# A change to a kernel

A Trainium2 kernel in Tile for eight cores. Each change is traced through the code before it is run; then its result is given, and at the end why.

## The inputs

From the reference program:

~~~python
D_MODEL = 1024
BATCH = 1
SEQ = 1024
DEPTH = 1
F32 = jnp.float32
N_META = 16
EPS = 1e-5
ROPE_THETA = 500000.0
ATT_HEADS = 8
ATT_KV_HEADS = 2
ATT_HEAD_DIM = 64
ATT_WIDTH = ATT_HEADS * ATT_HEAD_DIM
IDX_HEADS = 8
IDX_DIM = 32
IDX_SCALE = (IDX_DIM ** -0.5) * (IDX_HEADS ** -0.5)
TOPK_MAX = 256
Q_BLOCK = 128
HG_HEADS = 4
HG_DK = 128
HG_DV = 128
HG_KWIDTH = HG_HEADS * HG_DK
HG_WIDTH = HG_HEADS * HG_DV
HG_CHUNK = 64
N_EXPERTS = 32
TOP_K = 4
D_FF = 1024
SWIGLU_LIMIT = 7.0
SWIGLU_ALPHA = 1.702
MOE_BLOCK = 128
IN_SPLITS = (ATT_WIDTH, ATT_KV_HEADS * ATT_HEAD_DIM, ATT_KV_HEADS * ATT_HEAD_DIM,
             IDX_HEADS * IDX_DIM, IDX_DIM, IDX_HEADS,
             HG_KWIDTH, HG_KWIDTH, HG_WIDTH, HG_WIDTH, D_MODEL, D_MODEL)
IN_COLS = sum(IN_SPLITS)
kernel_name = "hybrid_dsa_hgrn2_moe_meta"
_drawn_inputs = setup_float32
def setup_float32(seed: int = 0) -> dict:
    key = jax.random.key(0)
    ks = jax.random.split(key, 20)
    D = D_MODEL
    def nrm(k, shape, scale):
        return jax.random.normal(k, shape, F32) * scale
    return {
        "x": nrm(ks[0], (BATCH, SEQ, D), 1.0),
        "meta_tokens": nrm(ks[1], (N_META, D), 1.0),
        "attn_norm_g": 1.0 + nrm(ks[2], (DEPTH, D), 0.01),
        "w_in": nrm(ks[3], (DEPTH, D, IN_COLS), D ** -0.5),
        "hgrn_norm_g": 1.0 + nrm(ks[4], (DEPTH, HG_WIDTH), 0.01),
        "w_up_attn": nrm(ks[5], (DEPTH, ATT_WIDTH, D), ATT_WIDTH ** -0.5),
        "w_up_hgrn": nrm(ks[6], (DEPTH, HG_WIDTH, D), HG_WIDTH ** -0.5),
        "w_out": nrm(ks[7], (DEPTH, D, D), D ** -0.5),
        "hgrn_lb_logits": nrm(ks[8], (DEPTH + 1, HG_KWIDTH), 0.5),
        "ffn_norm_g": 1.0 + nrm(ks[9], (DEPTH, D), 0.01),
        "router_w": nrm(ks[10], (DEPTH, D, N_EXPERTS), D ** -0.5),
        "router_b": nrm(ks[11], (DEPTH, N_EXPERTS), 0.01),
        "w_gate": nrm(ks[12], (DEPTH, N_EXPERTS, D, D_FF), D ** -0.5),
        "b_gate": nrm(ks[13], (DEPTH, N_EXPERTS, D_FF), 0.01),
        "w_up": nrm(ks[14], (DEPTH, N_EXPERTS, D, D_FF), D ** -0.5),
        "b_up": nrm(ks[15], (DEPTH, N_EXPERTS, D_FF), 0.01),
        "w_down": nrm(ks[16], (DEPTH, N_EXPERTS, D_FF, D), D_FF ** -0.5),
        "b_down": nrm(ks[17], (DEPTH, N_EXPERTS, D), 0.01),
        "final_norm_g": 1.0 + nrm(ks[18], (D,), 0.01),
    }
def setup_float32(seed=0):
    import zlib
    import numpy as np
    out = dict(_drawn_inputs(seed))
    spreads = {}
    factors = {'hgrn_norm_g': 2.882, 'b_gate': 8.0, 'b_up': 8.0, 'b_down': 8.0, 'final_norm_g': 5.808}
    for name, (base, spread) in spreads.items():
        noise = np.random.default_rng([zlib.crc32(name.encode()), seed]).standard_normal(out[name].shape)
        drawn = base * np.exp(spread * noise) if base else spread * noise
        out[name] = __import__('jax').numpy.asarray(drawn.astype(out[name].dtype))
    for name, factor in factors.items():
        out[name] = (out[name] * factor).astype(out[name].dtype)
    return out
def setup_inputs():
    return {k: jnp.asarray(v).astype(jnp.bfloat16) for k, v in setup_float32(0).items()}
~~~

## The kernel

This version passes the check below. Parts that the changes do not touch are left out, as marked.

~~~python
import numpy as np
import concourse.bass as bass
from concourse import mybir
from concourse.kernels.custom_comms import mesh
F32 = mybir.dt.float32
F16 = mybir.dt.float16
BF16 = mybir.dt.bfloat16
U32 = mybir.dt.uint32
U16 = mybir.dt.uint16
AF = mybir.ActivationFunctionType
ALU = mybir.AluOpType
AX = mybir.AxisListType
GROUPS = [list(range(8))]
EIGHT = ("core_a", "core_b", "hbm")
T = 128
NM = 16
NK = 1040
D = 1024
KT = 8
CAP = 192
CH = (128, CAP - 128)
NEG = -60000.0
N_BISECT = 15
N_BIS1 = 13
N_PRE = 3
W_OUT = 3
C_Q, C_K, C_V, C_IQ, C_IK, C_IW = 0, 512, 640, 768, 1024, 1056
C_HQ, C_HF, C_HI, C_HG, C_GA, C_GH = 1064, 1576, 2088, 2600, 3112, 4136
def input_shard_spec():
    return {
        "x": (None, EIGHT, None),
        "w_gate": (None, EIGHT, None, None),
        "w_up": (None, EIGHT, None, None),
        "w_down": (None, EIGHT, None, None),
        "b_gate": (None, EIGHT, None),
        "b_up": (None, EIGHT, None),
        "b_down": (None, EIGHT, None),
    }
DBG = None
def _rope_tables():
    pos = np.arange(1040, dtype=np.float32)
    def tab(d):
        rot = d // 4
        half = rot // 2
        inv = (np.float32(500000.0) ** (-np.arange(half, dtype=np.float32) * np.float32(2.0) / np.float32(rot))).astype(np.float32)
        ang = pos[:, None] * inv[None, :]
        return np.cos(ang).astype(np.float32), np.sin(ang).astype(np.float32)
    c64, s64 = tab(64)
    c32, s32 = tab(32)
    t = np.concatenate([c64, c64, -s64, s64, c32, c32, -s32, s32], axis=1)
    return np.ascontiguousarray(t.astype(np.float32))
def kernel(tc, ins, outs):
    nc = tc.nc
    V, S, G, PE, SY = nc.vector, nc.scalar, nc.gpsimd, nc.tensor, nc.sync
    out = outs[0]
    pid = nc.partition_id()
    def dbg(name, ap, dt=None):
        if DBG is None:
            return
        t = nc.dram_tensor("dbg_" + name, list(ap.shape), ap.dtype)
        SY.dma_start(out=t[tuple(slice(None) for _ in ap.shape)], in_=ap)
        DBG.append("dbg_" + name)
# ... lines 63 to 66 left out
    islot = np.tile(np.arange(256, dtype=np.float16)[None, :], (128, 1))
# ... lines 68 to 70 left out
    bm = (r[:, None] // 16 == np.arange(8)[None, :]).astype(np.float16)
    c16 = nc.inline_tensor(np.ascontiguousarray(np.concatenate([eye, lt, le, ones, islot, erep, bm], axis=1)), name="c16")
    p2 = np.tile((0.5 ** np.arange(1, N_BISECT + 1, dtype=np.float32))[None, :], (128, 1)).astype(np.float32)
    tok1 = (np.arange(8)[None, :] * 128 + r[:, None] + 1).astype(np.float32)
    pad = (1025 + r[:, None] + np.array([[0, 128]])).astype(np.float32)
    c32 = nc.inline_tensor(np.ascontiguousarray(np.concatenate([np.eye(128, dtype=np.float32), tok1, pad, np.tile(np.arange(8, dtype=np.float32)[None, :], (128, 1)), p2], axis=1)), name="c32")
    rope = nc.inline_tensor(_rope_tables(), name="rope_t")
    zall = nc.dram_tensor("zall", [1024, 1024], F16)
    ydr = [nc.dram_tensor("ydr%d" % i, [1024 + 192, 512], BF16) for i in range(2)]
    with tc.sbuf_pool(name="const", bufs=1) as cp, tc.sbuf_pool(name="keep", bufs=1) as kp, \
            tc.sbuf_pool(name="ew", bufs=N_PRE) as ew:
        C16 = cp.tile([128, 512 + 256 + 136], F16, name="C16")
        C32 = cp.tile([128, 146 + N_BISECT], F32, name="C32")
        ident, lt16, le16, ones16 = (C16[:, i * 128:(i + 1) * 128] for i in range(4))
        islot16 = C16[:, 512:768]
        ident32 = C32[:, 0:128]
        tok1c = C32[:, 128:136]
        pad2 = C32[:, 136:138]
        rank8 = C32[:, 138:146]
        pw2 = C32[:, 146:146 + N_BISECT]
# ... lines 91 to 93 left out
        def after(a, b, cls):
            tc.add_manual_dep(a.ins, b.ins.name, mybir.DependencyInfo(cls, mybir.DependencyReason.DATA), reason="order")
        def nosync(a, b):
            after(a, b, mybir.DependencyClass.NoSync)
        def bulk(out, in_, hold=None, w=W_OUT):
            d = SY.dma_start(out=out, in_=in_)
            for dep in ([hist[-w]] if len(hist) >= w else []) + ([hold] if hold is not None else []):
                after(d, dep, mybir.DependencyClass.Sync)
            hist.append(d)
        h = kp.tile([128, 1024], F32, name="h")
        esrc = []
        for e in range(4):
            for nm in ("w_gate", "w_up", "w_down"):
                esrc.append(ins[nm][0, e].rearrange("(k p) f -> p k f", p=128))
        ewt = {}
        def load_expert(i, pool, hold={}, w_out=W_OUT):
            w = ewt.get(i) or pool.tile([128, 8, 1024], BF16, name="wexp")
            for q in range(4):
                bulk(w[:, 2 * q:2 * q + 2, :], esrc[i][:, 2 * q:2 * q + 2, :], hold.get(q), w_out)
            ewt[i] = w
        bT = kp.tile([128, 120], F32, name="bT")
        with tc.sbuf_pool(name="pk", bufs=1) as pk, tc.sbuf_pool(name="wr", bufs=4) as wr, tc.sbuf_pool(name="r4", bufs=3) as r4, \
                tc.sbuf_pool(name="r2", bufs=10) as r2, tc.sbuf_pool(name="rh", bufs=6) as rh, \
                tc.psum_pool(name="ps2p", bufs=3) as ps2p, tc.psum_pool(name="ps1p", bufs=2) as ps1p:
            def ps1(shape, dt=F32):
                return ps1p.tile(shape, dt, name="ps1")
            def ps2():
                return ps2p.tile([128, 1024], F32, name="ps2")
            def f4(shape=(128, NK)):
                return r4.tile(list(shape), F32, name="f4", tag="f4")
            def t2(shape):
                return r2.tile(list(shape), F32, name="t2", tag="t2")
            def h2(shape, dt=F16):
                return rh.tile(list(shape), dt, name="h2", tag="h2")
            order = tc.manual_schedule(engines={mybir.EngineType.PE, mybir.EngineType.Activation, mybir.EngineType.DVE, mybir.EngineType.Pool, mybir.EngineType.SP})
            with order:
                xt = pk.tile([128, 1024], BF16, name="xt")
                mt = h2([16, 1024], BF16)
                qT = pk.tile([128, 4, 2, 128], F16, name="qT")
                iqT = pk.tile([128, 2, 4, 128], F16, name="iqT")
                G.memset(iqT[:], 0.0)
                G.memset(qT[:], 0.0)
                wz = pk.tile([128, 512], F16, name="wz")
                V.memset(wz[:], 0.0)
# ... lines 138 to 140 left out
                grow = pk.tile([8, 128], BF16, name="grow")
                vrow = pk.tile([120, 128], BF16, name="vrow")
                G.memset(vrow[0:8, :], 0.0)
                pidu = pk.tile([128, 1], U32, name="pidu")
                ropet = pk.tile([128, 48], F32, name="ropet")
                ropem = pk.tile([16, 48], F32, name="ropem")
                SY.dma_start(out=xt[:], in_=ins["x"][0])
                SY.dma_start(out=grow[:], in_=ins["attn_norm_g"][0].rearrange("(k p) -> k p", p=128))
                S.dma_start(out=C16[:], in_=c16[:, :])
                S.dma_start(out=mt[:], in_=ins["meta_tokens"][:, :])
                SY.dma_start(out=ropet[:], in_=rope[bass.ds(pid * 128 + 16, 128), :])
                win = ins["w_in"][0].rearrange("(k p) c -> p k c", p=128)
                def load_w(src, n, hold=None):
                    w = wr.tile([128, 8, 552], BF16, name="wa")
                    bulk(w[:, 0:4, 0:n], src[:, 0:4, :], hold)
                    bulk(w[:, 4:8, 0:n], src[:, 4:8, :])
                    return w
# ... lines 158 to 160 left out
                rwt = pk.tile([128, 8, 32], BF16, name="rwt")
                rbb = pk.tile([128, 32], BF16, name="rbb")
                hgb = pk.tile([128, 512], BF16, name="hgb")
                mhalf = cp.tile([128, 1], F32, name="mhalf")
                V.memset(mhalf[:], -0.5)
                pidf = kp.tile([128, 1], F32, name="pidf")
                pid128 = pk.tile([128, 1], F32, name="pid128")
                lbt = pk.tile([128, 4], F32, name="lbt")
                omh = pk.tile([128, 4], F32, name="omh")
                nomh = pk.tile([128, 4], F32, name="nomh")
                lbh = pk.tile([128, 4], F32, name="lbh")
                g2 = bT[:, 8:16]
                def rstd_of(src, n, sq, res, eps_n=1024.0):
                    S.activation(sq, src, AF.Square, accum_out=res)
                    op = V.tensor_scalar(res, res, 1.0 / eps_n, 1e-5, ALU.mult, ALU.add)
                    return G.tensor_tensor(res, res, mhalf[0:n, 0:1].to_broadcast([n, res.shape[1]]), ALU.pow)
                sqj = pk.tile([128, 1024], BF16, name="sqj")
                rs1 = pk.tile([128, 1], F32, name="rs1")
                rs1m = pk.tile([16, 1], F32, name="rs1m")
                xn = h2([128, 1024])
                xnm = h2([16, 1024])
                grf = pk.tile([8, 128], F16, name="grf")
# ... lines 183 to 197 left out
                g1t = pk.tile([128, 8], F32, name="g1t")
                V.tensor_copy(g1t[:], psg[:])
                xnT = pk.tile([128, 8, 144], F16, name="xnT")
# ... lines 201 to 205 left out
                for k in range(5, 8):
                    S.mul(xnT[:, k, 0:128], pt[:, k, :], g1t[:, k:k + 1])
                def proj_tok(ps, w, c0, n, meta=False):
                    cols = slice(128, 144) if meta else slice(0, 128)
                    for k in range(8):
                        PE.matmul(ps, lhsT=xnT[:, k, cols], rhs=w[:, k, c0:c0 + n], start=(k == 0), stop=(k == 7))
# ... lines 212 to 224 left out
                def rope_apply(dst, src, nh, d, tab, n, tg):
# ... lines 226 to 230 left out
                    a = pk.tile([n, nh, 2 * half], F32, name="ra" + tg)
                    b = pk.tile([n, nh, 2 * half], F32, name="rb" + tg)
# ... lines 233 to 237 left out
                kr = pk.tile([128, 2, 64], F16, name="kr")
                ii = pk.tile([128, 9, 32], F16, name="ii")
# ... lines 240 to 243 left out
                krep = pk.tile([128, 3, 128], F16, name="krep")
                V.tensor_copy(krep[:, 0:2, :].rearrange("p g (b d) -> p g b d", b=2), kr[:].unsqueeze(2).to_broadcast([128, 2, 2, 64]))
                V.tensor_copy(krep[:, 2, :].rearrange("p (b d) -> p b d", b=4), ii[:, 8:9, :].to_broadcast([128, 4, 32]))
                ksend = pk.tile([128, 512], F16, name="ksend")
# ... lines 248 to 252 left out
                gath = pk.tile([128, 8, 512], F16, name="gath")
# ... lines 254 to 273 left out
                dg = pk.tile([128, 8, 128], F16, name="dg")
                iw = pk.tile([128, 8], F32, name="iw")
                G.tensor_copy(iw[:], kvi[:, 544:552])
                G.tensor_tensor(dg[:], ident.unsqueeze(1).to_broadcast([128, 8, 128]), kvi[:, 544:552].unsqueeze(2).to_broadcast([128, 8, 128]), ALU.mult)
                scT = pk.tile([128, 4, 128], F16, name="scT")
                G.memset(scT[:], 0.0)
                zt = kp.tile([128, 1024], BF16, name="zt")
# ... lines 281 to 286 left out
                G.memset(one_r[:, :, 128:129], 0.0)
                def proj_feat(ps, w, c0, n):
                    for k in range(8):
                        PE.matmul(ps, lhsT=w[:, k, c0:c0 + 128], rhs=xnT[:, k, 0:n], start=(k == 0), stop=(k == 7))
# ... lines 291 to 293 left out
                kvm = pk.tile([16, 288], F32, name="kvm")
                S.copy(kvm[:], pmv[:])
                krm = pk.tile([16, 2, 64], F16, name="krm")
                rope_apply(krm, kvm[:, 0:128].rearrange("p (h d) -> p h d", d=64), 2, 64, ropem[:], 16, "km")
                ikm = pk.tile([16, 1, 32], F16, name="ikm")
                rope_apply(ikm, kvm[:, 256:288].rearrange("p (h d) -> p h d", d=32), 1, 32, ropem[:], 16, "im")
                krepm = pk.tile([16, 3, 128], F16, name="krepm")
# ... lines 301 to 313 left out
                kTm = pk.tile([128, 3, 16], F16, name="kTm")
                V.tensor_copy(kTm[:], pkm[:])
                vm = pk.tile([16, 128], F16, name="vm")
# ... lines 317 to 322 left out
                vrf = pk.tile([120, 128], F32, name="vrf")
# ... lines 324 to 326 left out
                mk = pk.tile([128, 8], F32, name="mk")
                V.tensor_scalar(mk[:], rank8, pidf[:], None, ALU.is_lt)
                nmk = pk.tile([128, 8], F32, name="nmk")
                V.tensor_scalar(nmk[:], mk[:], -1.0, 1.0, ALU.mult, ALU.add)
                cbias = pk.tile([128, 1024], F16, name="cbias")
                V.tensor_scalar(cbias[:], cb32[:, 0:1024], pid128[:], NEG, ALU.is_gt, ALU.mult)
                segs = ((0, 512), (512, 1024))
                def krhs(which, lo, hi):
                    return gath[:, lo // 128:hi // 128, which * 128:(which + 1) * 128]
                def kout(ps, lo, hi):
                    return ps[:, lo:hi].rearrange("p (a b) -> p a b", b=128)
                psS = ps2()
                mnx = pk.tile([128, 4], F32, name="mnx")
                mn, mx, tm1, tm2 = (mnx[:, i:i + 1] for i in range(4))
                def iqk(hh):
                    ph = ps2()
                    for lo, hi in segs:
                        PE.matmul(kout(ph, lo, hi), lhsT=iqT[:, hh // 4, hh % 4, :], rhs=krhs(2, lo, hi), start=True, stop=True)
                    return ph
# ... lines 346 to 348 left out
                for hh in range(8):
# ... lines 350 to 358 left out
                    if hh == 4:
                        rim = pk.tile([128, 8, 16], F32, name="rim")
                        S.activation(rim[:], pim[:], AF.Relu)
                        G.tensor_tensor(rim[:], rim[:], iw[:].unsqueeze(2).to_broadcast([128, 8, 16]), ALU.mult)
                        scm = pk.tile([128, 16], F32, name="scm")
# ... lines 364 to 369 left out
                    if hh == 5:
                        pvr = ps1([128, 128])
                        PE.matmul(pvr[:], lhsT=erep, rhs=vm[:], start=True, stop=True)
                        vrs = pk.tile([128, 128], F16, name="vrs")
                        S.copy(vrs[:], pvr[:])
                        vmb = pk.tile([128, 8, 64], F16, name="vmb")
# ... lines 376 to 398 left out
                wds = pk.tile([128, N_BISECT], F32, name="wds")
                V.tensor_scalar(wds[:], pw2, mx, None, ALU.mult)
                cand = pk.tile([128, N_BISECT + 1], F32, name="cand")
                cnt = pk.tile([128, N_BISECT], F32, name="cnt")
                stp = pk.tile([128, N_BISECT], F32, name="stp")
                bas = pk.tile([128, N_BISECT], F32, name="bas")
                junk = h2([128, NK], BF16)
                V.tensor_tensor(cand[:, 0:1], mn, wds[:, 0:1], ALU.add)
                def bisect(i):
                    V.tensor_scalar(junk[:], sc[:], cand[:, i:i + 1], None, ALU.is_ge, ALU.add, accum_out=cnt[:, i:i + 1])
                    nxt = min(i + 1, N_BISECT - 1)
                    V.tensor_tensor(bas[:, i:i + 1], cand[:, i:i + 1], wds[:, nxt:nxt + 1], ALU.subtract)
                    V.tensor_scalar(stp[:, i:i + 1], cnt[:, i:i + 1], 255.5, wds[:, i:i + 1], ALU.is_ge, ALU.mult)
                    V.tensor_tensor(cand[:, i + 1:i + 2], bas[:, i:i + 1], stp[:, i:i + 1], ALU.add)
# ... lines 413 to 429 left out
                vh = pk.tile([128, 512], F16, name="vh")
                vhm = pk.tile([16, 512], F16, name="vhm")
# ... lines 432 to 437 left out
                gs = pk.tile([128, 512], F16, name="gs")
                pgs = ps1([128, 512])
                proj_tok(pgs[:], w_hg, 0, 512)
                su = pk.tile([128, 520], U16, name="su")
# ... lines 442 to 455 left out
                gx = pk.tile([128, 512], F16, name="gx")
                S.activation(gx[:], pgs[:], AF.Copy, scale=0.5)
                sga = pk.tile([128, 8, 128], F16, name="sga")
                sgh = pk.tile([128, 8, 128], F16, name="sgh")
                def gate(i):
                    p = ps1([128, 4, 128])
                    for j in range(4):
                        proj_feat(p[:, j, :], w_g[i], j * 128, 128)
                    dst = sga if i >= 2 else sgh
                    q = i % 2
                    S.activation(dst[:, 4 * q:4 * q + 4, :], p[:], AF.Tanh, scale=0.5)
                kes = []
                gate(0)
                for i in range(4):
# ... lines 470 to 474 left out
                    if i == 1:
                        kdT = h2([128, 4, 128])
                        kdTm = pk.tile([16, 4, 128], F16, name="kdTm")
# ... lines 478 to 489 left out
                    if i == 3:
                        sall = pk.tile([128, 8, 520], U16, name="sall")
# ... lines 492 to 497 left out
                Stm = pk.tile([128, 4, 128], F16, name="Stm")
# ... lines 499 to 503 left out
                qe = pk.tile([128, 4, 128], F16, name="qe")
# ... lines 505 to 514 left out
                mb = h2([128, NK])
                V.tensor_scalar(mb[:], sc[:], cand[:, N_BISECT:N_BISECT + 1], -60000.0, ALU.is_lt, ALU.mult)
                dbg("sc", sc[:])
                dbg("mb", mb[:])
                dec = pk.tile([128, 7, 4], F32, name="dec")
# ... lines 520 to 523 left out
                wj = pk.tile([128, 7, 4], F32, name="wj")
# ... lines 525 to 541 left out
                def load_sq(src):
                    w = wr.tile([128, 4096], BF16, name="wa", tag="wa")
                    k = src.shape[1]
                    v = w[:].rearrange("p (k c) -> p k c", k=k)
                    bulk(v[:, 0:k // 2, :], src[:, 0:k // 2, :])
                    bulk(v[:, k // 2:k, :], src[:, k // 2:k, :])
                    return v
# ... lines 549 to 552 left out
                for i in range(3):
                    load_expert(i, ew)
                for yd in ydr:
                    for i in range(5):
                        n = 128 if i < 4 else 96
                        bulk(yd[i * 256:i * 256 + 2 * n, :].rearrange("(p a) c -> p (a c)", p=n), zt[0:n, :])
                g2b = pk.tile([128, 1024], BF16, name="g2b")
                bulk(g2b[:], ins["ffn_norm_g"][:, :].to_broadcast([128, 1024]))
                fgb = kp.tile([128, 1024], BF16, name="fgb")
                bulk(fgb[:], ins["final_norm_g"][:].unsqueeze(0).to_broadcast([128, 1024]))
                pwm4 = ps2()
                for i in range(6):
                    PE.matmul(pwm4[:, 0:512], lhsT=wz[:, 0:128], rhs=wz[:], start=True, stop=True)
# ... lines 566 to 569 left out
                lmm = pk.tile([128, 8, 16], F32, name="lmm")
                V.tensor_tensor(lmm[:], pml, mb[:, 1024:NK].unsqueeze(1).to_broadcast([128, 8, 16]), ALU.add)
                mm = pk.tile([128, 8], F32, name="mm")
                V.tensor_reduce(mm[:], lmm[:], AX.X, ALU.max)
                PE.matmul(pov[:, 0:512], lhsT=wz[:, 0:128], rhs=vmb[:].rearrange("p h d -> p (h d)"), start=True, stop=False, skip_group_check=True)
                nh = pk.tile([128, 8], F32, name="nh")
                hm = pk.tile([128, 8], F32, name="hm")
                sm = pk.tile([128, 8], F32, name="sm")
                def qk(hh):
                    ph = ps2()
                    for lo, hi in segs:
                        PE.matmul(kout(ph, lo, hi), lhsT=qT[:, hh // 2, hh % 2, :], rhs=krhs(hh // 4, lo, hi), start=True, stop=True)
                    return ph
# ... lines 583 to 585 left out
                def p_transpose(hh):
                    pp = pps_[hh] = ps1([128, 8, 128], F16)
                    for i in range(8):
                        PE.transpose(pp[:, i, :], Ps[hh][:, i * 128:(i + 1) * 128], ident)
                def p_copy(hh):
                    pT = pTs[hh] = h2([128, 8, 128])
                    if hh % 2:
                        S.copy(pT[:], pps_[hh][:])
                    else:
                        V.tensor_copy(pT[:], pps_[hh][:])
                def p_v(hh):
                    g = hh // 4
                    for i in range(8):
                        PE.matmul(pov[:, 64 * hh:64 * hh + 64], lhsT=pTs[hh][:, i, :], rhs=gath[:, i, 384 + 64 * g:384 + 64 * g + 64], start=False, stop=False, skip_group_check=True)
# ... lines 600 to 602 left out
                S16 = pk.tile([128, 4, 128], F16, name="S16")
                hr = pk.tile([128, 4], F32, name="hr")
# ... lines 605 to 607 left out
                def mix_h(q):
                    for j in range(4):
                        dt = q * 4 + j
                        for k in range(4):
                            PE.matmul(aux4[:, j, :], lhsT=wuh[:, k, dt * 128:(dt + 1) * 128], rhs=hgT[:, k, :], start=(k == 0), stop=(k == 3))
                def mix_e(q):
                    mv = mixa[:, q]
                    V.scalar_tensor_tensor(mv, sgh[:, 4 * q:4 * q + 4, :], 1.0, aux4, ALU.add, ALU.mult)
                def extra(hh):
                    if hh == 1:
                        PE.matmul(aux, lhsT=ident, rhs=Stm[:], start=True, stop=False)
                        for j in range(7):
                            PE.matmul(aux, lhsT=ident, rhs=sall[:, j, 0:512].bitcast(F16).rearrange("p (h e) -> p h e", h=4), start=False, stop=(j == 6))
# ... lines 621 to 641 left out
                for hh in range(8):
# ... lines 643 to 645 left out
                    P_ = Ps[hh] = h2([128, 1024])
# ... lines 647 to 656 left out
                nh8 = pk.tile([128, 8], F32, name="nh8")
                V.tensor_scalar(nh8[:], nh[:], 8.0, None, ALU.mult)
                V.tensor_tensor(lmm[:], lmm[:], nh8[:].unsqueeze(2).to_broadcast([128, 8, 16]), ALU.add)
                Pm = pk.tile([128, 8, 16], F16, name="Pm")
                S.activation(Pm[:], lmm[:], AF.Exp, scale=0.125)
                p_transpose(7)
                p_copy(6)
# ... lines 664 to 667 left out
                for i in range(4):
                    PE.transpose(aux16[:, i, :], hgr[:, i, :], ident)
                S.copy(hgT, aux16)
                pmT = ps1([128, 128], F16)
                PE.transpose(pmT[:], Pm[:].rearrange("p h m -> p (h m)"), ident)
                p_v(6)
                mix_h(0)
                PmT = pk.tile([128, 128], F16, name="PmT")
                S.copy(PmT[:], pmT[:])
                V.tensor_reduce(mm[:], Pm[:], AX.X, ALU.add)
                V.tensor_tensor(sm[:], sm[:], mm[:], ALU.add)
                V.reciprocal(sm[:], sm[:])
                p_v(7)
                PE.matmul(pov[:, 0:512], lhsT=PmT[:], rhs=vmb[:].rearrange("p h d -> p (h d)"), start=False, stop=True, skip_group_check=True)
                mix_e(0)
                att = pk.tile([128, 8, 64], F16, name="att")
                V.tensor_tensor(att[:], pov[:, 0:512].rearrange("p (h d) -> p h d", h=8), sm[:].unsqueeze(2).to_broadcast([128, 8, 64]), ALU.mult)
                mix_h(1)
                attT = pk.tile([128, 4, 128], F16, name="attT")
                p = ps1([128, 4, 128], F16)
                for i in range(4):
                    PE.transpose(p[:, i, :], att[:, 2 * i:2 * i + 2, :].rearrange("p h d -> p (h d)"), ident)
                V.tensor_copy(attT[:], p[:])
                mix_e(1)
# ... lines 692 to 704 left out
                    for q in range(2):
                        for k in range(4 * kq, 4 * kq + 4):
                            PE.matmul(phx[:, 512 * q:512 * q + 512], lhsT=mixT[:, k, :], rhs=wo[q][:, k, :], start=(k == 0), stop=(k == 7))
                for q in range(2):
                    V.scalar_tensor_tensor(h[:, 512 * q:512 * q + 512], phx[:, 512 * q:512 * q + 512], 0.5, xt[:, 512 * q:512 * q + 512], ALU.mult, ALU.add)
                dbg("h", h[:])
                rs2 = pk.tile([128, 1], F32, name="rs2")
                rstd_of(h[:], 128, sqj[:], rs2[:])
                rw2 = pk.tile([128, 8, 32], F32, name="rw2")
                V.tensor_tensor(rw2[:], rwt[:], g2.unsqueeze(2).to_broadcast([128, 8, 32]), ALU.mult)
                hT = f4([128, 8, 128])
                for q in range(2):
                    p = ps1([128, 4, 128])
                    for j in range(4):
                        k = 4 * q + j
                        PE.transpose(p[:, j, :], h[:, k * 128:(k + 1) * 128], ident32)
                    (S.copy if q else V.tensor_copy)(hT[:, 4 * q:4 * q + 4, :], p[:])
                pl = ps1([128, 32])
                for k in range(8):
                    PE.matmul(pl[:], lhsT=hT[:, k, :], rhs=rw2[:, k, :], start=(k == 0), stop=(k == 7))
                zv = zt[:].bitcast(F16)
                hold2 = V.scalar_tensor_tensor(zv, h[:], rs2[:], g2b[:], ALU.mult, ALU.mult)
                lg = pk.tile([128, 32], F32, name="lg")
                V.scalar_tensor_tensor(lg[:], pl[:], rs2[:], rbb[:], ALU.mult, ALU.add)
                m8 = pk.tile([128, 8], F32, name="m8")
                V.max(m8[:], lg[:])
                msk = pk.tile([128, 32], F32, name="msk")
                V.tensor_scalar(msk[:], lg[:], m8[:, 3:4], None, ALU.is_ge)
                nm1 = pk.tile([128, 1], F32, name="nm1")
                V.tensor_scalar(nm1[:], m8[:, 0:1], -1.0, None, ALU.mult)
                ex = pk.tile([128, 32], F32, name="ex")
                S.activation(ex[:], lg[:], AF.Exp, bias=nm1[:])
                gsum = pk.tile([128, 1], F32, name="gsum")
                V.tensor_tensor_reduce(ex[:], ex[:], msk[:], 1.0, 0.0, ALU.mult, ALU.add, gsum[:])
                V.reciprocal(gsum[:], gsum[:])
                gsend = kp.tile([128, 32], F32, name="gsend")
                V.tensor_scalar(gsend[:], ex[:], gsum[:], None, ALU.mult)
                dbg("gates", gsend[:])
                gall = kp.tile([128, 8, 32], F32, name="gall")
                with tc.collective(replica_groups=GROUPS, shared_outs=[gall[:], zall[:, :]], sems=2) as cc:
                    rz, rg_ = cc.sems
                    inc = cc.remote_dma_broadcast_einops(zall[:, 0:512], zv[:, 0:512], remote_sem=rz, repeat="R p f -> S (R p) f")
                    cc.wait_inc(rg_, cc.remote_dma_broadcast_einops(gall[:], gsend[:], remote_sem=rg_, repeat="R p f -> S p R f"), acquire=[gall[:]])
                    inc += cc.remote_dma_broadcast_einops(zall[:, 512:1024], zv[:, 512:1024], remote_sem=rz, repeat="R p f -> S (R p) f")
                    cc.wait_inc(rz, inc, acquire=[zall[:, :]])
        with tc.sbuf_pool(name="mo", bufs=1, reuse_waits="tile") as mo, tc.sbuf_pool(name="mx", bufs=4, reuse_waits="tile") as mxp, \
                tc.sbuf_pool(name="mw", bufs=2, reuse_waits="tile") as mw, tc.sbuf_pool(name="mys", bufs=4, reuse_waits="tile") as mys, tc.sbuf_pool(name="ew2", bufs=8 - N_PRE, reuse_waits="tile") as ew2, \
                tc.psum_pool(name="pg", bufs=5) as pgp, tc.psum_pool(name="pt", bufs=3) as ptp:
            def dyn(eng, ap, e):
                return ap.shape_from_register(shp[eng, e])
            def mm8(p, w, f, act, e):
                for k in range(8):
                    PE.matmul(dyn(PE, p, e), lhsT=w[:, k, f * 128:(f + 1) * 128], rhs=dyn(PE, act[:, k, :], e), start=(k == 0), stop=(k == 7))
            xeTs, aTs = {}, {}
            def x_in(e):
                xeT = xeTs[e] = mw.tile([128, 8, CAP], BF16, name="xeT")
                for c in range(2):
                    n = CH[c]
                    p = ptp.tile([128, 8, 128], F16, name="ptx")
                    for k in range(8):
                        PE.transpose(p[:, k, 0:n], xs[e, c][0:n, k * 128:(k + 1) * 128], ident[0:n, 0:n])
                    if c:
                        S.copy(xeT[:, :, 128 * c:128 * c + n], p[:, :, 0:n])
                    else:
                        V.tensor_copy(xeT[:, :, 128 * c:128 * c + n], p[:, :, 0:n])
                aTs[e] = mw.tile([128, 8, CAP], BF16, name="aT")
            def gate_up(e, q):
                wg, wu, xeT, aT = ewt[3 * e], ewt[3 * e + 1], xeTs[e], aTs[e]
                pg = pgp.tile([128, 2, CAP], F32, name="pg")
                pu = pgp.tile([128, 2, CAP], F32, name="pg")
                gg, uu, sg = gg2[q % 2], uu2[q % 2], sg2[q % 2]
                for j in range(2):
                    mm8(pg[:, j, :], wg, 2 * q + j, xeT, e)
                for j in range(2):
                    mm8(pu[:, j, :], wu, 2 * q + j, xeT, e)
                for j in range(2):
                    f = 2 * q + j
                    V.tensor_scalar(dyn(V, gg[:, j, :], e), dyn(V, pg[:, j, :], e), bT[:, 24 + e * 8 + f:25 + e * 8 + f], 7.0, ALU.add, ALU.min)
                S.activation(sg[:], gg[:], AF.Tanh, scale=0.851)
                for j in range(2):
                    f = 2 * q + j
                    S.activation(dyn(S, uu[:, j, :], e), dyn(S, pu[:, j, :], e), AF.Relu, bias=bT[:, 56 + e * 8 + f:57 + e * 8 + f])
                V.scalar_tensor_tensor(sg[:], sg[:], 1.0, gg[:], ALU.add, ALU.mult)
                V.tensor_scalar(uu[:], uu[:], 14.0, -6.0, ALU.min, ALU.add)
                V.tensor_tensor(aT[:, 2 * q:2 * q + 2, :], uu[:], sg[:], ALU.mult)
            def down(e, q):
                wd, aT, yT = ewt[3 * e + 2], aTs[e], yT2[e % 2]
                pd = pgp.tile([128, 2, CAP], F32, name="pg")
                for j in range(2):
                    mm8(pd[:, j, :], wd, 2 * q + j, aT, e)
                for j in range(2):
                    f = 2 * q + j
                    S.activation(dyn(S, yT[:, f, :], e), dyn(S, pd[:, j, :], e), AF.Identity, scale=0.5, bias=bT[:, 88 + e * 8 + f:89 + e * 8 + f])
            def y_out(e, k0, k1):
                yT = yT2[e % 2]
                first = {}
                for c in range(2):
                    n = CH[c]
                    p = ptp.tile([128, 8, 128], F16, name="ptx")
                    for k in range(k0, k1):
                        PE.transpose(p[0:n, k, :], yT[:, k, 128 * c:128 * c + n], ident)
                    ys = mys.tile([128, 1024], BF16, name="ys")
                    V.tensor_scalar(ys[0:n, 128 * k0:128 * k1], p[0:n, k0:k1, :].rearrange("p k f -> p (k f)"), gsl[0:n, e, c:c + 1], None, ALU.mult)
                    for i in range(k0 // 4, k1 // 4):
                        d = G.indirect_dma_start(out=ydr[i][:, :], out_offset=bass.IndirectOffsetOnAxis(ap=ixs[0:n, e, c:c + 1], axis=0),
                                             in_=ys[0:n, 512 * i:512 * i + 512], in_offset=None, compute_op=ALU.add)
                        if c:
                            tc.declare_no_dep(d.ins, first[i].ins, reason="rows of different slots")
                        first[i] = d
            def slots(e):
                oh = ohs[e % 2]
                for t in range(8):
                    d = V.tensor_scalar(oh[:, t, :], islot16, posm[:, t, e:e + 1], None, ALU.is_equal)
                    g_ = d if t == 0 else g_
                pix = ptp.tile([128, 2, 2], F32, name="ptx")
                for c in range(2):
                    for t in range(8):
                        PE.matmul(pix[:, c, :], lhsT=oh[:, t, 128 * c:128 * c + 128], rhs=tg[:, t, e, :], start=(t == 0), stop=(t == 7))
                V.scalar_tensor_tensor(ixt[:, e, :], pix[:, :, 0], 0.5, pad2, ALU.is_lt, ALU.mult)
                V.scalar_tensor_tensor(ixf[:, e, :], pix[:, :, 0], -1.0, ixt[:, e, :], ALU.add, ALU.add)
                V.tensor_scalar(ixg[:, e, :], ixf[:, e, :], 1023.0, None, ALU.min)
                V.tensor_copy(ixs[:, e, :], ixf[:, e, :])
                V.tensor_copy(gsl[:, e, :], pix[:, :, 1])
                for c in range(2):
                    xs[e, c] = mxp.tile([128, 1024], F16, name="xs")
                    G.indirect_dma_start(out=xs[e, c][0:CH[c], :], out_offset=None, in_=zall[:, :],
                                              in_offset=bass.IndirectOffsetOnAxis(ap=ixg[0:CH[c], e, c:c + 1], axis=0))
                return g_
            def widths(eng):
                for e in range(4):
                    rg = eng.value_load(cnu[0:1, e:e + 1], min_val=1, max_val=CAP)
                    sr = eng.shape_register(e)
                    eng.move_shape([sr], [[(1, rg)]])
                    shp[eng, e] = sr
            shp = {}
            with tc.manual_schedule(engines={mybir.EngineType.PE, mybir.EngineType.Activation, mybir.EngineType.DVE}):
                oh8 = mo.tile([128, 8], F32, name="oh8")
                V.tensor_scalar(oh8[:], rank8, pidf[:], None, ALU.is_equal)
                gt = mo.tile([128, 8, 4, 8], F32, name="gt")
                V.tensor_tensor(gt[:].rearrange("p t e c -> p t c e"), gall[:].rearrange("p t (c e) -> p t c e", e=4),
                                oh8[:].unsqueeze(1).unsqueeze(3).to_broadcast([128, 8, 8, 4]), ALU.mult)
                go = mo.tile([128, 8, 4], F32, name="go")
                V.tensor_reduce(go[:], gt[:], AX.X, ALU.add)
                m16 = mo.tile([128, 8, 4], F16, name="m16")
                V.tensor_scalar(m16[:], go[:], 0.0, None, ALU.is_gt)
                tg = mo.tile([128, 8, 4, 2], F16, name="tg")
                V.tensor_copy(tg[:, :, :, 0], tok1c.unsqueeze(2).to_broadcast([128, 8, 4]))
                V.tensor_copy(tg[:, :, :, 1], go[:])
                pps = ptp.tile([128, 8, 4], F32, name="ptx")
                PE.matmul(pps[:], lhsT=lt16, rhs=m16[:], start=True, stop=False)
                for i in range(7):
                    PE.matmul(pps[:, i + 1:8, :], lhsT=ones16, rhs=m16[:, i:i + 1, :].to_broadcast([128, 7 - i, 4]), start=False, stop=(i == 6))
                pcn = ptp.tile([128, 4], F32, name="ptx")
                for i in range(8):
                    PE.matmul(pcn[:], lhsT=ones16, rhs=m16[:, i, :], start=(i == 0), stop=(i == 7))
                posm = mo.tile([128, 8, 4], F32, name="posm")
                V.scalar_tensor_tensor(posm[:], pps[:], 1.0, m16[:], ALU.add, ALU.mult)
                hold4 = V.tensor_scalar(posm[:], posm[:], -1.0, None, ALU.add)
                cnf = mo.tile([128, 4], F32, name="cnf")
                V.tensor_scalar(cnf[:], pcn[:], float(CAP), 1.0, ALU.min, ALU.max)
                cnu = mo.tile([128, 4], U32, name="cnu")
                V.tensor_copy(cnu[:], cnf[:])
                gsl = mo.tile([128, 4, 2], F32, name="gsl")
                ixs = mo.tile([128, 4, 2], U32, name="ixs")
                ixg = mo.tile([128, 4, 2], U32, name="ixg")
                ixf = mo.tile([128, 4, 2], F32, name="ixf")
                ixt = mo.tile([128, 4, 2], F32, name="ixt")
                gg2, uu2, sg2 = ([mo.tile([128, 2, CAP], F16, name="%s%d" % (nm, i)) for i in range(2)] for nm in ("gg", "uu", "sg"))
                yT2 = [mo.tile([128, 8, CAP], F16, name="yT%d" % i) for i in range(2)]
                xs = {}
                ohs = [mo.tile([128, 8, 256], F16, name="oh%d" % i) for i in range(2)]
                ewt[7] = ew2.tile([128, 8, 1024], BF16, name="wexp")
                load_expert(3, ew2, {3: hold4})
                slots(0)
                for eng in (PE, S, V):
                    widths(eng)
                for tl in gg2 + uu2 + sg2 + yT2:
                    G.memset(tl[:], 0.0)
                hold6 = slots(1)
                load_expert(4, ew2, {0: hold4, 1: hold6})
                for i in range(5, 12):
                    load_expert(i, ew if 8 <= i < 8 + N_PRE else ew2)
                x_in(0)
                for e in range(4):
                    for q in range(4):
                        gate_up(e, q)
                        if e < 2 and q == 1:
                            slots(e + 2)
                        if e and q == 1:
# ... lines 894 to 903 left out
                pwm5 = pgp.tile([128, 2, CAP], F32, name="pg")
                for i in range(30):
                    PE.matmul(pwm5[:].rearrange("p a b -> p (a b)"), lhsT=ident, rhs=yT2[0][:, 0:2, :], start=True, stop=True)
                rat, oat = (ew2.tile([128, 8, 1024], BF16, name="wexp") for _ in range(2))
                ra, oall = ([t[:, 4 * i:4 * i + 4, :].rearrange("p a (b c) -> p (a b) c", b=2) for i in range(2)] for t in (rat, oat))
                with tc.collective(replica_groups=GROUPS, shared_outs=[rat[:]], sems=2) as cc:
                    for i in range(2):
                        inc = cc.remote_dma_broadcast_einops(ra[i], ydr[i][0:1024, :], remote_sem=cc.sems[i], rearrange="R (S p) c -> S p R c")
                        cc.wait_inc(cc.sems[i], inc, acquire=[ra[i]])
                idb = mo.tile([128, 128], BF16, name="idb")
                V.tensor_copy(idb[:], ident)
                sq2 = mo.tile([128, 1024], BF16, name="sq2")
                rs3 = mo.tile([128, 2], F32, name="rs3")
                for i in range(2):
                    hs = h[:, 512 * i:512 * i + 512]
                    pc = ptp.tile([128, 512], F32, name="ptx")
# ... lines 920 to 926 left out
                ob = mo.tile([128, 1024], BF16, name="ob")
                with tc.collective(replica_groups=GROUPS, shared_outs=[oat[:]], sems=2) as cc:
                    for i in range(2):
                        cs = slice(512 * i, 512 * i + 512)
# ... lines 931 to 933 left out
                for i in range(2):
                    cs = slice(512 * i, 512 * i + 512)
                    SY.dma_start(out=out[0].rearrange("(r p) d -> p r d", p=128)[:, :, cs], in_=oall[i])
~~~

## The check

Each version is built for the chip and then run in the instruction-level simulator with its race detector on. The run must end, and the outputs must be finite and agree with the reference within bounds. A version can fail by a data race, a semaphore race, a deadlock, NaN or inf, wrong values, a read of memory that it has not written, or a refusal by the build. The simulator fills memory that was never written with NaN and refuses most reads of bytes that still belong to an earlier tile. Tile gives a tile its slot at its first write; tiles of one tag take their slots in the order in which the code first writes them, while other ready work may be reordered; a deadlock over slots is found when the kernel is built. The race detector takes semaphore waits and drains, with what follows from them, as order. Queue order serves between TensorE's matmuls and transposes, except in the row-tile case below; on another engine it does not order a compute instruction's write after an earlier compute instruction's read, whatever the distance. It also counts as data races, when nothing orders them, two engines on one PSUM bank and 32-partition quadrant, reads included; two matmuls from different row tiles of one tiling mode into one bank and quadrant; and two Pool instructions in which different Q7 cores both read or both write the same 16 partitions, the cores being counted from each operand's start partition. A wait on an engine's compute instruction covers its earlier compute instructions. Most reads of SBUF or PSUM bytes last written under another tensor's name are refused, padding included.

## Change 1, to the kernel above

~~~diff
--- before.py
+++ after.py
@@ -128,6 +128,15 @@
             order = tc.manual_schedule(engines={mybir.EngineType.PE, mybir.EngineType.Activation, mybir.EngineType.DVE, mybir.EngineType.Pool, mybir.EngineType.SP})
             with order:
                 xt = pk.tile([128, 1024], BF16, name="xt")
+                rs2 = pk.tile([128, 1], F32, name="rs2")
+                rw2 = pk.tile([128, 8, 32], F32, name="rw2")
+                lg = pk.tile([128, 32], F32, name="lg")
+                m8 = pk.tile([128, 8], F32, name="m8")
+                msk = pk.tile([128, 32], F32, name="msk")
+                nm1 = pk.tile([128, 1], F32, name="nm1")
+                ex = pk.tile([128, 32], F32, name="ex")
+                gsum = pk.tile([128, 1], F32, name="gsum")
+                g2b = pk.tile([128, 1024], BF16, name="g2b")
                 mt = h2([16, 1024], BF16)
                 qT = pk.tile([128, 4, 2, 128], F16, name="qT")
                 iqT = pk.tile([128, 2, 4, 128], F16, name="iqT")
@@ -556,7 +565,6 @@
                     for i in range(5):
                         n = 128 if i < 4 else 96
                         bulk(yd[i * 256:i * 256 + 2 * n, :].rearrange("(p a) c -> p (a c)", p=n), zt[0:n, :])
-                g2b = pk.tile([128, 1024], BF16, name="g2b")
                 bulk(g2b[:], ins["ffn_norm_g"][:, :].to_broadcast([128, 1024]))
                 fgb = kp.tile([128, 1024], BF16, name="fgb")
                 bulk(fgb[:], ins["final_norm_g"][:].unsqueeze(0).to_broadcast([128, 1024]))
@@ -708,9 +716,7 @@
                 for q in range(2):
                     V.scalar_tensor_tensor(h[:, 512 * q:512 * q + 512], phx[:, 512 * q:512 * q + 512], 0.5, xt[:, 512 * q:512 * q + 512], ALU.mult, ALU.add)
                 dbg("h", h[:])
-                rs2 = pk.tile([128, 1], F32, name="rs2")
                 rstd_of(h[:], 128, sqj[:], rs2[:])
-                rw2 = pk.tile([128, 8, 32], F32, name="rw2")
                 V.tensor_tensor(rw2[:], rwt[:], g2.unsqueeze(2).to_broadcast([128, 8, 32]), ALU.mult)
                 hT = f4([128, 8, 128])
                 for q in range(2):
@@ -724,17 +730,11 @@
                     PE.matmul(pl[:], lhsT=hT[:, k, :], rhs=rw2[:, k, :], start=(k == 0), stop=(k == 7))
                 zv = zt[:].bitcast(F16)
                 hold2 = V.scalar_tensor_tensor(zv, h[:], rs2[:], g2b[:], ALU.mult, ALU.mult)
-                lg = pk.tile([128, 32], F32, name="lg")
                 V.scalar_tensor_tensor(lg[:], pl[:], rs2[:], rbb[:], ALU.mult, ALU.add)
-                m8 = pk.tile([128, 8], F32, name="m8")
                 V.max(m8[:], lg[:])
-                msk = pk.tile([128, 32], F32, name="msk")
                 V.tensor_scalar(msk[:], lg[:], m8[:, 3:4], None, ALU.is_ge)
-                nm1 = pk.tile([128, 1], F32, name="nm1")
                 V.tensor_scalar(nm1[:], m8[:, 0:1], -1.0, None, ALU.mult)
-                ex = pk.tile([128, 32], F32, name="ex")
                 S.activation(ex[:], lg[:], AF.Exp, bias=nm1[:])
-                gsum = pk.tile([128, 1], F32, name="gsum")
                 V.tensor_tensor_reduce(ex[:], ex[:], msk[:], 1.0, 0.0, ALU.mult, ALU.add, gsum[:])
                 V.reciprocal(gsum[:], gsum[:])
                 gsend = kp.tile([128, 32], F32, name="gsend")
@@ -748,7 +748,7 @@
                     inc += cc.remote_dma_broadcast_einops(zall[:, 512:1024], zv[:, 512:1024], remote_sem=rz, repeat="R p f -> S (R p) f")
                     cc.wait_inc(rz, inc, acquire=[zall[:, :]])
         with tc.sbuf_pool(name="mo", bufs=1, reuse_waits="tile") as mo, tc.sbuf_pool(name="mx", bufs=4, reuse_waits="tile") as mxp, \
-                tc.sbuf_pool(name="mw", bufs=2, reuse_waits="tile") as mw, tc.sbuf_pool(name="mys", bufs=4, reuse_waits="tile") as mys, tc.sbuf_pool(name="ew2", bufs=8 - N_PRE, reuse_waits="tile") as ew2, \
+                tc.sbuf_pool(name="mw", bufs=2, reuse_waits="tile") as mw, tc.sbuf_pool(name="mys", bufs=4, reuse_waits="tile") as mys, tc.sbuf_pool(name="ov", bufs=1, reuse_waits="tile") as ov, tc.sbuf_pool(name="ew2", bufs=8 - N_PRE, reuse_waits="tile") as ew2, \
                 tc.psum_pool(name="pg", bufs=5) as pgp, tc.psum_pool(name="pt", bufs=3) as ptp:
             def dyn(eng, ap, e):
                 return ap.shape_from_register(shp[eng, e])
@@ -837,6 +837,72 @@
                     eng.move_shape([sr], [[(1, rg)]])
                     shp[eng, e] = sr
             shp = {}
+            def overflow():
+                posr = mo.tile([128, 8, 4], F32, name="posr")
+                cru = mo.tile([128, 4], U32, name="cru")
+                crp = mo.tile([128, 4], F32, name="crp")
+                oh = ov.tile([128, 8, 128], F16, name="o_oh")
+                x_ = ov.tile([128, 1024], F16, name="o_x")
+                xT = ov.tile([128, 8, 128], BF16, name="o_xT")
+                a_ = ov.tile([128, 8, 128], BF16, name="o_a")
+                wst = [ov.tile([128, 8, 128], BF16, name="o_w%d" % i) for i in range(2)]
+                yT, ys = oh, x_
+                ysb = ov.tile([128, 1024], BF16, name="o_ys")
+                gg, uu, sg = (mo.tile([128, 128], F16, name="o_" + nm) for nm in ("g", "u", "s"))
+                of = mo.tile([128, 3], F32, name="o_f")
+                ou = mo.tile([128, 2], U32, name="o_u")
+                V.tensor_scalar(posr[:], posm[:], -float(CAP), None, ALU.add)
+                def mm(p, w, act):
+                    for k in range(8):
+                        PE.matmul(p, lhsT=w[:, k, :], rhs=act[:, k, :], start=(k == 0), stop=(k == 7))
+                with tc.For_i(0, -(-(1024 - CAP) // 128)) as _:
+                    V.tensor_scalar(crp[:], crm[:], 0.0, None, ALU.max)
+                    V.tensor_copy(cru[:], crp[:])
+                    for e in range(4):
+                        rv = nc.values_load(cru[0:1, e:e + 1], min_val=0, max_val=1024)
+                        with tc.If(rv > 0):
+                            for t in range(8):
+                                V.tensor_scalar(oh[:, t, :], islot16[:, 0:128], posr[:, t, e:e + 1], None, ALU.is_equal)
+                            pix = ptp.tile([128, 2], F32, name="ptx")
+                            for t in range(8):
+                                PE.matmul(pix[:], lhsT=oh[:, t, :], rhs=tg[:, t, e, :], start=(t == 0), stop=(t == 7))
+                            V.tensor_scalar(of[:, 0:1], pix[:, 0:1], 0.5, pad2[:, 0:1], ALU.is_lt, ALU.mult)
+                            V.scalar_tensor_tensor(of[:, 1:2], pix[:, 0:1], -1.0, of[:, 0:1], ALU.add, ALU.add)
+                            V.tensor_scalar(ou[:, 0:1], of[:, 1:2], 1023.0, None, ALU.min)
+                            V.tensor_copy(ou[:, 1:2], of[:, 1:2])
+                            V.tensor_copy(of[:, 2:3], pix[:, 1:2])
+                            G.indirect_dma_start(out=x_[:], out_offset=None, in_=zall[:, :], in_offset=bass.IndirectOffsetOnAxis(ap=ou[:, 0:1], axis=0))
+                            p = ptp.tile([128, 8, 128], F16, name="ptx")
+                            for k in range(8):
+                                PE.transpose(p[:, k, :], x_[:, k * 128:(k + 1) * 128], ident)
+                            V.tensor_copy(xT[:], p[:])
+                            for f in range(8):
+                                ps = []
+                                for i in range(2):
+                                    SY.dma_start(out=wst[i][:], in_=esrc[3 * e + i][:, :, f * 128:(f + 1) * 128])
+                                    pg = pgp.tile([128, 128], F32, name="pg")
+                                    mm(pg[:], wst[i], xT)
+                                    ps.append(pg)
+                                V.tensor_scalar(gg[:], ps[0][:], bT[:, 24 + e * 8 + f:25 + e * 8 + f], 7.0, ALU.add, ALU.min)
+                                S.activation(sg[:], gg[:], AF.Tanh, scale=0.851)
+                                S.activation(uu[:], ps[1][:], AF.Relu, bias=bT[:, 56 + e * 8 + f:57 + e * 8 + f])
+                                V.scalar_tensor_tensor(sg[:], sg[:], 1.0, gg[:], ALU.add, ALU.mult)
+                                V.tensor_scalar(uu[:], uu[:], 14.0, -6.0, ALU.min, ALU.add)
+                                V.tensor_tensor(a_[:, f, :], uu[:], sg[:], ALU.mult)
+                            for f in range(8):
+                                SY.dma_start(out=wst[f % 2][:], in_=esrc[3 * e + 2][:, :, f * 128:(f + 1) * 128])
+                                pd = pgp.tile([128, 128], F32, name="pg")
+                                mm(pd[:], wst[f % 2], a_)
+                                S.activation(yT[:, f, :], pd[:], AF.Identity, scale=0.5, bias=bT[:, 88 + e * 8 + f:89 + e * 8 + f])
+                            p = ptp.tile([128, 8, 128], F16, name="ptx")
+                            for k in range(8):
+                                PE.transpose(p[:, k, :], yT[:, k, :], ident)
+                            V.tensor_scalar(ysb[:], p[:].rearrange("p k f -> p (k f)"), of[:, 2:3], None, ALU.mult)
+                            for i in range(2):
+                                G.indirect_dma_start(out=ydr[i][:, :], out_offset=bass.IndirectOffsetOnAxis(ap=ou[:, 1:2], axis=0),
+                                                     in_=ysb[:, 512 * i:512 * i + 512], in_offset=None, compute_op=ALU.add)
+                    V.tensor_scalar(posr[:], posr[:], -128.0, None, ALU.add)
+                    V.tensor_scalar(crm[:], crm[:], -128.0, None, ALU.add)
             with tc.manual_schedule(engines={mybir.EngineType.PE, mybir.EngineType.Activation, mybir.EngineType.DVE}):
                 oh8 = mo.tile([128, 8], F32, name="oh8")
                 V.tensor_scalar(oh8[:], rank8, pidf[:], None, ALU.is_equal)
@@ -862,6 +928,12 @@
                 hold4 = V.tensor_scalar(posm[:], posm[:], -1.0, None, ALU.add)
                 cnf = mo.tile([128, 4], F32, name="cnf")
                 V.tensor_scalar(cnf[:], pcn[:], float(CAP), 1.0, ALU.min, ALU.max)
+                cmx = mo.tile([128, 1], F32, name="cmx")
+                V.tensor_reduce(cmx[:], pcn[:], AX.X, ALU.max)
+                cmu = mo.tile([128, 1], U32, name="cmu")
+                V.tensor_copy(cmu[:], cmx[:])
+                crm = mo.tile([128, 4], F32, name="crm")
+                V.tensor_scalar(crm[:], pcn[:], -float(CAP), None, ALU.add)
                 cnu = mo.tile([128, 4], U32, name="cnu")
                 V.tensor_copy(cnu[:], cnf[:])
                 gsl = mo.tile([128, 4, 2], F32, name="gsl")
@@ -884,6 +956,10 @@
                 load_expert(4, ew2, {0: hold4, 1: hold6})
                 for i in range(5, 12):
                     load_expert(i, ew if 8 <= i < 8 + N_PRE else ew2)
+            rmax = nc.values_load(cmu[0:1, 0:1], min_val=0, max_val=1024)
+            with tc.If(rmax > CAP):
+                overflow()
+            with tc.manual_schedule(engines={mybir.EngineType.PE, mybir.EngineType.Activation, mybir.EngineType.DVE}):
                 x_in(0)
                 for e in range(4):
                     for q in range(4):
~~~

### Trace

1. The hunks in order.
 - (a) Nine `pk.tile(...)` calls (`rs2`, `rw2`, `lg`, `m8`, `msk`, `nm1`, `ex`, `gsum`, `g2b`) move to the top of the first phase.
 - (b) Their old declarations go; their writes and reads stay.
 - (c) A new pool `ov`, bufs=1, opens between `mys` and `ew2`.
 - (d) A function `overflow()` has a `For_i` with four nested `If`s, new tiles in `mo` and `ov`, PSUM tags `pg` and `ptx`, and DMAs on SP and Pool.
 - (e) `cmx`, `cmu` and `crm` are computed from `pcn`.
 - (f) The second manual schedule closes after the `load_expert` loop. Then come `rmax = nc.values_load(cmu...)`, `If(rmax > CAP)`, and a reopened manual schedule.

2. Moved declarations: does any read now precede a write? `rs2` is still first written by `rstd_of`, `g2b` by `bulk(g2b[:], ...)`, `lg` by the `scalar_tensor_tensor` on `pl`, and the rest at their old writers. A slot comes with the first write, not with `tile()`, and `pk` has one buffer per distinct name. Shapes and names are unchanged. Closed by those writers.

3. Space in the second phase, in bytes per partition.
 - `const`: C16 904 x 2 = 1808, C32 161 x 4 = 644, `mhalf` 4. Padded to 32: 1824 + 672 + 32 = 2528.
 - `keep`: 4096 + 480 + 32 + 2048 + 2048 + 128 + 1024 = 9856.
 - `ew` 3 x 16384 = 49152; `ew2` 5 x 16384 = 81920.
 - `mx` 8192; `mw` 2 x (3072 + 3072) = 12288; `mys` 8192.
 - `mo`, old printed tiles: 32 + 1024 + 128 + 64 + 128 + 128 + 64 (`cnf`, `cnu`) + 160 (index tiles) + 4608 + 6144 + 8192 + 256 + 2048 + 32 + 2048 = 25056.
 - `mo`, new: `posr` 128, three F16 [128,128] tiles 768, seven small tiles 224 = 1120.
 - `ov`: seven tiles of 2048 = 14336.
 The sum is 212640. The Trainium skill's SBUF page gives about 208 KiB usable after the DMA scratch, that is 212992. The printed tiles fit with little to spare. Any tile of these pools allocated in the omitted lines would count too; none is known. The closure is therefore thin.

4. New sums. `V.tensor_reduce(cmx[:], pcn[:], AX.X, ALU.max)` and `V.tensor_scalar(crm[:], pcn[:], -float(CAP), None, ALU.add)` each read one PSUM input and write SBUF, which VectorE may do. `pcn` is completed by the eighth `PE.matmul(... stop=(i == 7))`, and Tile puts a wait on it. `ones16` as lhsT gives every partition the same counts, so `cmu[0:1, 0:1]` holds the largest count. It lies in 0 to 1024, within the declared `max_val=1024`. `pcn` was already read by `cnf`, so its `ptx` buffer is held only two DVE instructions longer. With three buffers, `pps`, `pcn` and the `pix` of `slots(0)` fit together.

5. Is the branch taken? There are 1024 tokens x 4 choices over 32 experts, a mean of 128. The earlier version drops every row past slot 191, since `islot16` is matched only over the 192 columns used by `CH`, and it passes. A count above 192 is therefore unlikely, though tolerance could hide a small one. The body is traced as well.

6. Body. Trips: `-(-(1024 - 192) // 128)` = 7. `posr` starts as `posm - 192`. On trip 0 row 192 matches slot 0 and row 319 slot 127; on trip 3 `posr` has fallen by 384, so row 576 is slot 0; on trip 6 rows 960 to 1087 are covered. Unselected tokens begin at -193 and only fall, so they never match. `crm` falls in step, and `If(rv > 0)` skips finished experts. For an empty slot pix is 0, giving `of[:,1] = -1 + 1025 + r`, a dump row 1024 to 1151 in the 1216-row `ydr`. The gather index is clamped to 1023 by the `min`.

7. Body aliases. `yT = oh`: `oh` is last read by the `pix` matmuls and then wholly rewritten by eight `S.activation(yT[:, f, :], ...)` before the transposes; the same tile object carries the dependency. `ys` is assigned and never used; `ysb` holds the BF16 rows. `wst[i]` is rewritten per `f` by an SP DMA after the previous matmuls, a WAR that Tile tracks. Each `pg` tile of 512 bytes has its own slot in the five-buffer tag. Pool touches only SBUF and DRAM here. `a_` gets all eight slices before `mm(pd[:], wst[f % 2], a_)`. Values match the main path: the same 7.0 clamp, 0.851 tanh, 14/-6 and 0.5 scale.

8. Are the main path's additions to `ydr` ordered against those of the overflow? Both use `compute_op=ALU.add`, and the DMA page of the Trainium skill warns that overlapping accumulates lose writes. `declare_no_dep` in `y_out` names only `first[i]`, the other chunk of the same expert and call. The dependency on the overflow scatters stays with Tile.

9. Slots across the branch, the main deadlock question. Loads 3 to 7 fill the five `ew2` slots. Loads 8, 9 and 10 need the `ew` slots of experts' weights 0 to 2, and load 11 needs the slot of weight 3. Those are released by matmuls of `gate_up` and `down`, which follow the `If`. Must loads 8 to 11 be issued ahead of the `If`? The manual schedule names PE, Activation and DVE only, so the SP loads may be moved. The `If` is scheduled as one unit and only its interior must stay together. The `If` reads none of `ewt` and uses neither `wexp` tag, so it does not wait on those loads, and they may be placed after it. No cycle is forced. It remains a risk if the builder pins every earlier instruction before the branch.

10. State across the branch. `xs[0..1]`, `ixs`, `gsl`, `cnu` and the shape registers are written before the `If`, and the body writes none of them; it uses its own `of`, `ou`, `x_`. The body's `mm` and `oh` are local names, so `mm8` and `ohs` are unaffected. `crm` is changed only inside and not read afterwards. The zeros in `gg2`, `uu2`, `sg2`, `yT2` come from `G.memset` before the branch. `tc.For_i(0, 7)` omits a step; whether that defaults to 1 is builder behaviour.

11. Weighing. No race, stale read or wrong operand appears. The riskiest new access is the late `wexp` loading across the branch, closed by SP lying outside `manual_schedule(engines={PE, Activation, DVE})`. Next is the space sum, a little under the limit. The forecast is a pass, with a build deadlock or a space refusal as the remaining ways to fail.

Verdict before the run: it passes the check (chance of passing: 71 in 100).

### Result

The version deadlocked.

~~~text
concourse.bass_interp.DeadlockException: Deadlock detected!
Tile o_u_1851 (needed by I-1942, InstActivation from kernel.py::888) is waiting for a slot of tag 'o_u' (without tag= or offset=, a tile's tag is its name) of pool 'mo' (bufs=1); all of that tag's slots are held by o_u_1854.
Tile pg_2009 (needed by I-2010, InstMatmult from kernel.py::857) is waiting for a slot of tag 'pg' (without tag= or offset=, a tile's tag is its name) of pool 'pg' (bufs=5); all of that tag's slots are held by pg_1931, pg_1957, pg_1973, pg_1983, pg_1999.
If the tiles on a line above must be live at the same time, raise bufs= for their tag or give some of them another tag.
Core 0, ins I-1944, InstTensorScalarPtr from kernel.py::890 deadlocked waiting for instruction I-1942, InstActivation from kernel.py::888 to complete in instruction I-1944
Core 0, ins I-1945, InstTensorTensor from kernel.py::891 deadlocked waiting for instruction I-1944, InstTensorScalarPtr from kernel.py::890 to complete in instruction I-1945
Core 0, ins I-1967, InstActivation from kernel.py::887 deadlocked waiting for instruction I-1945, InstTensorTensor from kernel.py::891 to complete in instruction I-1967
Core 0, ins I-1968, InstActivation from kernel.py::888 deadlocked waiting for instruction I-1944, InstTensorScalarPtr from kernel.py::890 to complete in instruction I-1968
Core 0, ins I-1968, InstActivation from kernel.py::888 deadlocked waiting for instruction I-1945, InstTensorTensor from kernel.py::891 to complete in instruction I-1968
Core 0, ins I-1969, InstTensorScalarPtr from kernel.py::889 deadlocked waiting for instruction I-1967, InstActivation from kernel.py::887 to complete in instruction I-1969
Core 0, ins I-1970, InstTensorScalarPtr from kernel.py::890 deadlocked waiting for instruction I-1968, InstActivation from kernel.py::888 to complete in instruction I-1970
[cut]
~~~

## Trying a fix

The message has `o_u_1851`, needed by the Activation I-1942 of line 888, waiting on tag `o_u` of pool `mo`, whose one slot `o_u_1854` holds. A tile's tag is its name. The generator over `("g", "u", "s")` names `uu` "o_u", and change 1 gives `ou`, two tiles later, the same name. `ou` is written before the gather and read last by the two scatters into `ydr`. Those need `ysb`, hence `yT`, `a_`, and so `uu`, which cannot be written while `ou` lives: a cycle. The five held `pg` tiles and `pg_2009` follow, since the activations and DVE work that would free them stand behind I-1942. The message is cut after I-1970. The repair must give the index tile its own tag. A second buffer would cost 256 bytes more, a new name one padded 32-byte slot. No other printed name in `overflow()` repeats within its pool.

~~~diff
--- before.py
+++ after.py
@@ -851,5 +851,5 @@
                 gg, uu, sg = (mo.tile([128, 128], F16, name="o_" + nm) for nm in ("g", "u", "s"))
                 of = mo.tile([128, 3], F32, name="o_f")
-                ou = mo.tile([128, 2], U32, name="o_u")
+                ou = mo.tile([128, 2], U32, name="o_i")
                 V.tensor_scalar(posr[:], posm[:], -float(CAP), None, ALU.add)
                 def mm(p, w, act):
~~~

With tag `o_i`, `ou` can live from the gather to the scatters while `uu` takes the slot of `o_u`, so the activations drain the `pg` tiles. The trace's seven small tiles already counted `ou` apart, so its total of 212640 stands, a little under the limit of about 208 KiB, with left-out lines unknown. The first deadlock may have hidden one over loads 8 to 11 of `wexp` across the `If`; the message names no `wexp` tile, which favours a pass. Chance of passing: 73 in 100.

The patched version passed the check.

The run confirms that a tag of its own for `ou` cures the deadlock; the patched version was not run on a chip. It gives up one padded 32-byte slot, and no overlap or part of the change. Renaming `uu` would serve as well. "two tiles later" is three after `uu`. "No other printed name in `overflow()` repeats within its pool" is false: `ptx` and `pg` do, with three and five buffers.

## Why change 1 failed

The message states the rule: without `tag=` or `offset=`, a tile's tag is its name. The check's text adds that a slot is given at the first write. With one buffer, the last read of the tile written first (here `ou`) must not depend on the first write of the other (here `uu`). Before the change no printed tile had an `o_` name, and the printed generated names in `mo` ended in a number, so they did not meet.

On a chip. The build stops while the instructions are being ordered, so no program exists and nothing reaches a chip.

The trace in hindsight. Step 7 went wrong. It visited the body's aliases, "`yT = oh`", `ys` and `wst`, but compared Python variables and not tile names. Step 2 had stated that `pk`, a bufs=1 pool, has "one buffer per distinct name", yet that was never applied to the new `mo` tiles.

Step 3 counted `uu` and `ou` separately; the failing version gives them one slot of 256 bytes, so its printed total is 212608, not 212640. The latter fits the patched version.

Step 7 also says each `pg` tile has its own slot. One expert's body makes 8 x 2 + 8 = 24 of them over five slots.

Two details, which do not bear on the deadlock, are also off. Step 4 holds `pcn` two DVE instructions longer, but the copy to `cmu` stands between the two new reads, so it is three. Step 5 says `islot16` is matched over 192 columns; `slots` compares all 256 columns of `oh`, and it is `CH` in the gather and in `y_out` that drops the slots from 192 on.

Step 9 put the main deadlock question on `wexp` across the branch. The patched version keeps those loads and passes, so that risk did not stop the build. Step 5's unlikely branch gives no cover, since its body is scheduled at build time.

To carry over. When a change adds tiles to a bufs=1 pool, expand every generated `name=` and look for duplicates. For two tiles of one tag with one buffer, check that the last read of the one written first does not depend on the other's first write, even in a branch that the inputs may never take.
